# A change to a kernel

A Trainium2 kernel in raw Bass. Each change is traced through the code before it is run; then its result is given, and at the end why.

## The inputs

From the reference program:

~~~python
D_MODEL = 1024
BATCH = 1
SEQ = 256
DEPTH = 2
GRID_W = 64
CTX_LEN = 256
EPS = 1e-6
NEG_INF = -1e30
D_A = 1024
K_A = 3
N_HEADS = 8
N_KV = 2
HEAD_DIM = 128
GROUP = N_HEADS // N_KV
Q_W = N_HEADS * HEAD_DIM
KV_W = N_KV * HEAD_DIM
WINDOW = 128
BLOCK = 128
ROPE_THETA = 10000.0
D_C = 1024
K_C = 4
LRU_BLOCKS = 8
LRU_BS = D_C // LRU_BLOCKS
LRU_C = 8.0
D_D = 1024
K_D = 31
N_BRANCH = 4
D_FF = -(-8 * D_MODEL // (3 * 256)) * 256
SPLIT_SIZES = (D_A, D_A, D_A, Q_W, KV_W, KV_W, D_C, D_C, D_D, D_D, N_BRANCH * D_MODEL)
N_IN = 3 * D_A + Q_W + 2 * KV_W + 2 * D_C + 2 * D_D + N_BRANCH * D_MODEL
kernel_name = 'hybrid_parallel_dit_block'
_drawn_inputs = setup_inputs
def setup_inputs(seed: int = 0) -> dict:
    key = jax.random.key(seed)
    ks = iter(jax.random.split(key, 40))
    f32 = jnp.float32
    def nrm(shape, scale):
        return jax.random.normal(next(ks), shape, f32) * scale
    u = jax.random.uniform(next(ks), (DEPTH, 2, D_C), f32, 0.9, 0.999)
    s = u ** (1.0 / LRU_C)
    lam = jnp.log(s) - jnp.log1p(-s)
    return {
        'x': nrm((BATCH, SEQ, D_MODEL), 1.0),
        'c': nrm((BATCH, D_MODEL), 1.0),
        'ctx': nrm((BATCH, CTX_LEN, D_MODEL), 1.0),
        'c_ctx': nrm((D_MODEL,), 1.0),
        'w_mod': nrm((DEPTH, D_MODEL, 6 * D_MODEL), 0.5 * D_MODEL ** -0.5),
        'b_mod': nrm((DEPTH, 6 * D_MODEL), 0.02),
        'g_mix': 1.0 + nrm((DEPTH, D_MODEL), 0.02),
        'w_in': nrm((DEPTH, D_MODEL, N_IN), D_MODEL ** -0.5),
        'conv_a': nrm((DEPTH, K_A, D_A), K_A ** -0.5),
        'sink': nrm((DEPTH, N_HEADS), 0.5),
        'conv_c': nrm((DEPTH, K_C, D_C), K_C ** -0.5),
        'conv_c_b': nrm((DEPTH, D_C), 0.02),
        'lru_wa': nrm((DEPTH, 2, LRU_BLOCKS, LRU_BS, LRU_BS), LRU_BS ** -0.5),
        'lru_ba': nrm((DEPTH, 2, D_C), 0.02),
        'lru_wx': nrm((DEPTH, 2, LRU_BLOCKS, LRU_BS, LRU_BS), LRU_BS ** -0.5),
        'lru_bx': nrm((DEPTH, 2, D_C), 0.02),
        'lru_lam': lam,
        'conv_d': nrm((DEPTH, K_D, D_D), K_D ** -0.5),
        'conv_d_b': nrm((DEPTH, D_D), 0.02),
        'ln_d_g': 1.0 + nrm((DEPTH, D_D), 0.02),
        'ln_d_b': nrm((DEPTH, D_D), 0.02),
        'w_a_out': nrm((DEPTH, D_A, D_MODEL), D_A ** -0.5),
        'w_b_out': nrm((DEPTH, Q_W, D_MODEL), Q_W ** -0.5),
        'w_c_out': nrm((DEPTH, D_C, D_MODEL), D_C ** -0.5),
        'w_d_out': nrm((DEPTH, D_D, D_MODEL), D_D ** -0.5),
        'w_out': nrm((DEPTH, D_MODEL, D_MODEL), D_MODEL ** -0.5),
        'g_ffn': 1.0 + nrm((DEPTH, D_MODEL), 0.02),
        'w_ffn_in': nrm((DEPTH, D_MODEL, 2 * D_FF), D_MODEL ** -0.5),
        'w_ffn_out': nrm((DEPTH, D_FF, D_MODEL), D_FF ** -0.5),
        'g_final': 1.0 + nrm((D_MODEL,), 0.02),
    }
def setup_inputs(seed=0):
    import zlib
    import numpy as np
    out = dict(_drawn_inputs(seed))
    spreads = {}
    factors = {'g_mix': 3.714,
     'sink': 8.0,
     'lru_ba': 48.656,
     'lru_bx': 37.798,
     'conv_d_b': 38.489,
     'ln_d_g': 64.0,
     'ln_d_b': 64.0,
     'g_ffn': 7.502,
     'g_final': 8.419,
     'conv_c_b': 3.563}
    for name, (base, spread) in spreads.items():
        noise = np.random.default_rng([zlib.crc32(name.encode()), seed]).standard_normal(out[name].shape)
        drawn = base * np.exp(spread * noise) if base else spread * noise
        out[name] = jnp.asarray(drawn.astype(out[name].dtype))
    for name, factor in factors.items():
        out[name] = (out[name] * factor).astype(out[name].dtype)
    return out
~~~

## The kernel

This version passes the check below. Parts that the changes do not touch are left out, as marked.

~~~python
from contextlib import ExitStack
import numpy as np
import concourse.bass as bass
from concourse import mybir
P = 128
F32 = mybir.dt.float32
F32R = mybir.dt.float32r
ALU = mybir.AluOpType
ACT = mybir.ActivationFunctionType
AX = mybir.AxisListType
ds = bass.ds
DEPTH = 2
D = 1024
KC = D // P
NX = 256
NC = 256
NT = NX + NC
HEADS, KVH, HD = 8, 2, 128
# ... lines 19 to 26 left out
SLAB = KC * 2 * P
HALF = SLAB // 2
NMOD = 6 * KC // 2
MOD_FIRST = 2 * KC // 2
MOD_IN = {(0, "d_out"): (2, MOD_FIRST // 2, 2), (0, "w_out"): (2, MOD_FIRST // 2 + 4, 0), (0, "ff_in0"): (2, NMOD // 2, 0),
          (0, "ff_in1"): (1, NMOD // 2 + KC, 0)}
CONV_SHARES = {"c_out": (5, 5, 5, 5, 5, 5, 5, 3), "b_out": (4, 5, 5, 5, 5, 5, 5, 5), "a_cu": (4,) * 8, "a_b": (4, 4, 4, 3)}
CONV_EARLY = sum(CONV_SHARES["c_out"])
# ... lines 35 to 37 left out
    taps.insert(CONV_EARLY, (0, TAPS_D - 1))
    return taps
def conv_taps(stage, n):
    first = 0
    for name, shares in CONV_SHARES.items():
        if name == stage:
            first += sum(shares[:n])
# ... lines 45 to 51 stand in the diff
_cols, _at = {}, 0
for _name, _n in (("b_mod", 48), ("g_mix", 8), ("g_ffn", 8), ("conv_a", 24), ("conv_c", 32), ("conv_c_b", 8),
                  ("ba", 16), ("bx", 16), ("lam", 16), ("conv_d", 248), ("conv_d_b", 8), ("ln_g", 8), ("ln_b", 8),
                  ("g_final", 8), ("sink", 8)):
    _cols[_name] = _at
    _at += _n
NPRM = _at
STAGES = [("c_in", 8), ("kv", 2), ("q", 4), ("d_in", 8), ("c_out", 8), ("b_out", 8), ("a_cu", 8), ("a_b", 4),
          ("a_out", 8), ("d_out", 8), ("w_out", 4)]
# ... lines 61 to 63 left out
def pair_base(layer, stage):
    n = layer * LAYER_SLABS
    for name, k in STAGES:
        if name == stage:
            return n // 2
        n += k
    raise KeyError(stage)
# ... lines 71 to 79 left out
def build(nc, stream, modw, lruw, xT, cT, prm, rope, consts, outT):
    with ExitStack() as ctx:
# ... lines 82 to 85 left out
        X = sb("X", KC * NT)
        HH = sb("HH", KC * NT, F32R)
        HL = sb("HL", KC * NT, F32R)
        ZH = sb("ZH", KC * NT, F32R)
        ZL = sb("ZL", KC * NT, F32R)
        S = sb("S", KC * NT)
        G = sb("G", KC * GW)
        CD = sb("CD", KC * NT)
        PADA = sb("PADA", 2 * GW)
        RAW = sb("RAW", 2 * SLAB)
        WH = sb("WH", 2 * SLAB, F32R)
        WL = sb("WL", 2 * SLAB, F32R)
        TMP = sb("TMP", 7 * NT)
        PRM = sb("PRM", DEPTH * NPRM)
# ... lines 100 to 104 left out
        SILC = sb("SILC", 32 * KC)
# ... lines 106 to 112 left out
        PS = ctx.enter_context(nc.psum_tensor("PS", [P, 8, 512], F32))
        HB = LT[:, 32:64]
        EPSC, EPS4 = EPST[:, 0:1], EPST[:, 1:2]
        IDENT, ONES, ROT = CST[:, 0:P], CST[:, P:2 * P], CST[:, 2 * P:3 * P]
# ... lines 117 to 119 left out
        def tmp(i, a=0, b=NT):
            return TMP[:, i * NT + a:i * NT + b]
        KT = [tmp(0), tmp(1)]
        VT = [[TMP[:, (2 + c // 2) * NT + (c % 2) * 256 + kv * P:(2 + c // 2) * NT + (c % 2) * 256 + kv * P + P]
               for c in range(4)] for kv in range(KVH)]
        PR = [tmp(4), PADA[:, 0:NT]]
        PT = [tmp(5), PADA[:, NT:2 * NT]]
        QS = [[S[:, (2 + s) * NT + q * P:(2 + s) * NT + q * P + P] for q in range(4)] for s in range(2)]
# ... lines 128 to 137 left out
        def row(t, j, w=NT, a=0):
            return t[:, j * NT + a:j * NT + a + w] if isinstance(j, int) else t[:, ds(j * NT + a, w)]
# ... lines 140 to 143 left out
        def bank(b, w=NT, a=0):
            return PS[:, b, a:a + w]
# ... lines 146 to 153 left out
        hi_done = [sem(f"hi_done{s}") for s in range(2)]
        lo_done = [sem(f"lo_done{s}") for s in range(2)]
# ... lines 156 to 230 left out
        L = []
# ... lines 232 to 235 left out
        def all_out(e, l, stage):
            for s in range(2):
                e.wait_ge(slab_out[s], pair_base(l, stage) + 1)
        def read(e, l, stage):
            for s in range(2):
                e.wait_ge(tile_done[s], 2 * pair_base(l, stage))
        def out_of(e, l, stage, n):
            e.wait_ge(slab_out[n % 2], pair_base(l, stage) + n // 2 + 2)
# ... lines 244 to 248 left out
        def _(sp):
            def load(n, s):
                sp.dma_start(RAW[:, s * SLAB:(s + 1) * SLAB], slab_of(stream, n)).then_inc(raw_loaded[s], 16)
            def load_mod(n, s):
                sp.dma_start(CD[:, s * SLAB:(s + 1) * SLAB], slab_of(modw, n)).then_inc(mod_loaded[s], 16)
# ... lines 254 to 256 left out
            for j in range(2):
                part = slice(j * KC // 2 * NT, (j + 1) * KC // 2 * NT)
                sp.dma_start(X[:, part], xT[:, part]).then_inc(x_loaded[j], 16)
# ... lines 260 to 272 left out
            for l in range(DEPTH):
# ... lines 274 to 276 left out
                def loads(first, end, mods=0, use=0):
                    cuts = [pair_base(l, name) - 1 for name in ("d_in", "c_out", "b_out")]
                    edges = [first] + [x for x in cuts if first < x < end] + [end]
                    for lo, hi in zip(edges, edges[1:]):
                        moved = 8 if cuts[0] <= lo < cuts[1] else -8 if cuts[1] <= lo < cuts[2] else 0
                        with sp.Fori(lo, hi) as i:
                            for s in range(2):
                                sp.wait_ge(lo_done[s], 2 * (i + 1))
                                load(2 * i + (2 + s + moved), s)
                                for r in range(mods):
                                    slot = r if mods == 2 else s
                                    u = i + (use - first) if mods == 1 else 2 * i + (use - 2 * first + s)
                                    sp.wait_ge(mod_used[slot], u)
                                    load_mod(2 * u + slot, slot)
                at = pair_base(l, "c_in")
                for name in [k for ll, k in MOD_IN if ll == l]:
                    mods, use, skip = MOD_IN[l, name]
                    end = pair_base(l, name) + dict(STAGES)[name] // 2
                    start = pair_base(l, name) + skip
# ... lines 296 to 299 left out
                    loads(start, end, mods, use)
                    at = end
                loads(at, (l + 1) * LAYER_SLABS // 2 - (l == DEPTH - 1))
            sp.wait_ge(fin_v, 1 + KC)
            sp.dma_start(outT, CD[:, 0:KC * NX]).then_inc(out_stored, 16)
            sp.wait_ge(out_stored, 16)
        @block.gpsimd
        def _(pool):
            def low(m, s, h):
                pool.wait_ge(hi_done[s], 2 * m + (h + 1))
# ... lines 310 to 318 stand in the diff
                    first, halves = pair_base(l, name) + 1, 0 if name == "c_in" else 2 if l == 0 or name in POOL_WHOLE else 1
                    if halves == runs[-1][2]:
                        first = runs.pop()[0]
# ... lines 322 to 337 stand in the diff
                return nc.tensor.matmul(out, lhs, rhs, start=start, stop=stop)
            def begin(m, s, halves=2):
                pe.wait_ge(lo_done[s], 2 * m + halves)
                pe.wait_ge(slab_out[s], m + 1)
            def second_half(m, s):
                pe.wait_ge(lo_done[s], 2 * m + 2)
            def in_order(l, name, first):
                i = [x for x, _ in STAGES].index(name)
                if first:
                    l, name = (l, STAGES[i - 1][0]) if i else (l - 1, STAGES[-1][0])
                return l <= 0 or name in POOL_WHOLE
            def products(s, t, z, w, k, nk=KC):
                zh, zl = z
                out = bank(2 * s + t, w)
                a = s * SLAB + k * 2 * P + t * P
                wh, wl = WH[:, a:a + P], WL[:, a:a + P]
# ... lines 354 to 356 left out
            def slab(m, s, ops, nk=KC, before=None, mods=(), ready=None, order=(0, 1), halves=2):
                begin(m, s, halves)
                if ready is not None:
                    for k in range(nk):
                        pe.wait_ge(ready[0], (k + 1) * ready[1])
                        if k == KC // 2 and halves == 1:
                            second_half(m, s)
                        for t, (z, w) in enumerate(ops):
                            last = products(s, t, z, w, k, nk)
                            if k == nk - 1:
                                last.then_inc(tile_done[s], 1)
# ... lines 368 to 371 left out
                for j, t in enumerate(order):
                    z, w = ops[t]
                    for k in range(nk):
                        if before is not None and z is Z and (t == 0 or ops[0][0] is not Z):
                            before(k)
                        if j == 0 and k == KC // 2 and halves == 1:
                            second_half(m, s)
                        last = products(s, t, z, w, k, nk)
                    last.then_inc(tile_done[s], 1)
                    for slot, u in mods:
                        (mod_products, mod_columns)[j](slot, u)
            def stage(l, name, ops, nk=KC, before=None, pairs=None, ready=None):
                b = pair_base(l, name)
                first, end = pairs or (0, dict(STAGES)[name] // 2)
                mods, use, skip = MOD_IN.get((l, name), (0, 0, 0))
                def pair(i, start):
                    for s in range(2):
# ... lines 389 to 392 left out
                        slab(i + b, s, ops, nk, before if start == 0 else None, slots, ready if start == 0 and s == 0 else None,
                             halves=1 if in_order(l, name, start == 0) else 2)
                if first == 0:
                    pair(0, 0)
                    first = 1
                for lo, hi in [(first, skip), (skip, end)] if skip > first else [(first, end)]:
# ... lines 399 to 401 left out
            def mod_rows_of(slot, w):
                for k in range(KC):
                    g = k % 4
                    last = nc.tensor.matmul(PS[32 * g:32 * g + 32, 5 + slot, 0:2 * P], SILC[:, 32 * k:32 * k + 32],
                                            w[:, k * 2 * P:(k + 1) * 2 * P], start=k < 4, stop=k >= 4,
                                            tile_position=(0, 32 * g))
                last.then_inc(mod_used[slot], 1)
# ... lines 409 to 411 left out
            def mod_columns(slot, u):
                pe.wait_ge(mod_copied[slot], u + 1)
                at = 8 * u + (4 * slot - mod_base[0])
                for t in range(2):
                    last = mm(PS[:, 4, ds(at + 2 * t, 2)] if not isinstance(at, int) else PS[:, 4, at + 2 * t:at + 2 * t + 2],
                              MROW[slot][:, t * P:(t + 1) * P], SEL, True, True)
                last.then_inc(mod_cols, 1)
            H, Z = (HH, HL), (ZH, ZL)
            mod_base = [0]
            pe.wait_ge(par_loaded, 32)
            def square_sums(l, nm, w, tiles_):
                for k in tiles_:
                    pe.wait_ge(L[l][nm + "_a"].sem if l < DEPTH else fin_a, k + 1)
                    last = mm(bank(7, w), ONES, row(S, k, w), k == 0, k == KC - 1)
                return last
            def stage_and_sums(l, name, nk, before, after, nm, w, wo):
                b = pair_base(l, name)
                for n in range(4):
# ... lines 430 to 432 left out
                    slab(i + b, s, [(Z, wo), (Z, wo)], nk, before if n == 0 else None, slots,
                         halves=1 if in_order(l, name, i == 0) else 2)
                pe.wait_ge(L[after][nm + "_s"].sem if after < DEPTH else fin_s, KC - 3)
                mm(bank(7, w), ONES, row(S, 0, w), True, False)
                square_sums(after, nm, w, range(KC - 2, KC)).then_inc(L[after][nm + "_p"].sem if after < DEPTH else fin_p, 1)
            def squares(l, nm, w):
                for k in range(KC):
                    pe.wait_ge(L[l][nm + "_a"].sem, k + 1)
                    last = mm(bank(7, w), ONES, row(S, k, w), k == 0, k == KC - 1)
                last.then_inc(L[l][nm + "_p"].sem, 1)
# ... lines 443 to 454 left out
            for l in range(DEPTH):
# ... lines 456 to 461 left out
                def gates(n):
# ... lines 463 to 465 left out
                    for g in range(4):
                        last = mm(bank(4 + g), CD[:, n * NT + g * P:n * NT + (g + 1) * P], tmp(n % 2), True, True)
                    last.then_inc(a["ci_p"].sem, 1)
# ... lines 469 to 484 left out
                for c in range(NT // P):
                    out = PS[:, 2 + c // 2, (c % 2) * 2 * P:(c % 2 + 1) * 2 * P]
                    for k in range(KC):
# ... lines 488 to 491 left out
                        last = mm(out, HL[:, h0:h0 + P], WH[:, w0:w0 + 2 * P], False, k == KC - 1)
                    if c % 2:
                        last.then_inc(tile_done[1], 1)
# ... lines 495 to 505 left out
                def scores(n, u, kv, s):
                    if u == 0:
                        pe.wait_ge(a["di_qs"].sem, n + 1)
                    if u < 2:
                        last = mm(bank(4 + u), QS[s][u], KT[kv], True, True)
                    else:
                        for q in range(2):
                            last = mm(bank(6, NC, q * NC), QS[s][2 + q],
                                      KT[kv][:, NX:NT], True, True)
                    last.then_inc(a["di_s"].sem, 1)
                def turn(n, u):
                    pe.wait_ge(dv.sem, dv.at(n, f"q{u}"))
                    for q in range(4):
                        last = nc.tensor.transpose(bank(4 + u, P, q * P), PR[u % 2][:, q * P:(q + 1) * P], IDENT)
                    last.then_inc(dp.sem, 1)
                def weigh(n, u, kv):
                    pe.wait_ge(da.sem, da.at(n, f"t{u}"))
                    if u < 2:
                        for q in range(4):
                            last = mm(bank(7, P, u * P), VT[kv][q], PT[u][:, q * P:(q + 1) * P], q == 0, q == 3)
                    else:
                        for q in range(2):
                            for r in range(2):
                                last = mm(bank(7, P, NX + q * P), VT[kv][2 + r],
                                          PT[0][:, (2 * q + r) * P:(2 * q + r + 1) * P], r == 0, r == 1)
                    last.then_inc(dp.sem, 1)
                for n in range(HEADS):
                    kv, s = n // (HEADS // KVH), n % 2
# ... lines 534 to 542 left out
                    for x, steps in parts + [("", 2 * KC)]:
                        for done in range(done, steps):
# ... lines 545 to 547 left out
                            last = products(s, t, H, W, k)
                            if k == KC - 1:
                                last.then_inc(tile_done[s], 1)
# ... lines 551 to 556 left out
                stage(l, "c_out", [(H, W), (Z, W)], before=lambda k: pe.wait_ge(a["ci_l"].sem, k + 1), pairs=(0, 3))
# ... lines 558 to 560 left out
                stage(l, "b_out", [(H, W), (Z, W)], before=lambda k: pe.wait_ge(a["bz_l"].sem, a["bz_l"].at(k, "z")))
# ... lines 562 to 567 left out
                for k in range(KC):
                    last = mm(bank(4, W), ONES, row(CD, k, W), k == 0, k == KC - 1)
                last.then_inc(lp.sem, 1)
                stage(l, "a_out", [(H, W), (Z, W)], pairs=(1, 2))
                pe.wait_ge(la.sem, la.at(0, f"q{KC - 1}"))
                for k in range(KC):
                    last = mm(seqs(bank(5, W), seqs_of(l)), ONES, padded(k, seqs_of(l)), k == 0, k == KC - 1)
                last.then_inc(lp.sem, 1)
# ... lines 576 to 583 left out
                stage_and_sums(l, "w_out", KC, lambda k: pe.wait_ge(a["ws_v"].sem, k + 1), l, "n2", W, W)
# ... lines 585 to 593 left out
        def _(act):
            def fn(out, in_, f, **kw):
                return nc.scalar.activation(out, in_, f, **kw)
            def high(m, s):
                act.wait_ge(raw_loaded[s], 16 * m + 16)
                for h in range(2):
                    x = slice(s * SLAB + h * HALF, s * SLAB + (h + 1) * HALF)
                    fn(WH[:, x], RAW[:, x], ACT.Copy).then_inc(hi_done[s], 1)
# ... lines 602 to 612 left out
            def stage(l, name, body, high_first=True, some=None):
                b, pairs = pair_base(l, name), dict(STAGES)[name] // 2
                last = (l, name) == (DEPTH - 1, STAGES[-1][0])
# ... lines 616 to 629 left out
                lo, hi = some or (0, pairs - last)
                for start, end in [(lo, skip), (skip, hi)] if skip > lo else [(lo, hi)]:
                    with act.Fori(start, end) as i:
                        for s in range(2):
                            one(i, s, start=start)
                if last:
                    for s in range(2):
                        one(pairs - 1, s, more=False)
            def norm_squares(l, nm, w, tiles_):
                for k in tiles_:
                    fn(row(S, k, w) if k else bank(7, w), row(X, k, w), ACT.Square)\
                        .then_inc(L[l][nm + "_a"].sem if l < DEPTH else fin_a, 1)
            def stage_and_squares(l, name, after, nm, w):
                b, end = pair_base(l, name), (l, name) == (DEPTH - 1, STAGES[-1][0])
                mods, use, skip = MOD_IN.get((l, name), (0, 0, 0))
                table(ACT.Sqrt)
                for n in range(4):
# ... lines 647 to 649 left out
                    if n < (2 if end else 3):
                        tiles(i + b, s)
                        high(i + b + 1, s)
                    first = L[l][residual_of(name) + "_v"]
                    act.wait_ge(first.sem, first.at(n, "x0"))
# ... lines 655 to 657 left out
            def norm_root(l, nm, c_all):
                na, np_ = L[l][nm + "_a"].sem, L[l][nm + "_p"].sem
                act.wait_ge(np_, 1)
                fn(tmp(0, 0, c_all * NX), bank(7, c_all * NX), ACT.Sqrt, scale=1.0 / D, bias=EPSC).then_inc(na, 1)
            def norm_high(l, nm, shift, c_all):
                na, nv = L[l][nm + "_a"].sem, L[l][nm + "_v"].sem
# ... lines 664 to 670 stand in the diff
                    act.wait_ge(L[l - 1]["lam_v"].sem, len(L[l - 1]["lam_v"].names))
                ls = L[l]["lam_a"].sem
                fn(LT[:, 0:16], par(l, "lam", 0, 16), ACT.Abs).then_inc(ls, 1)
                act.wait_ge(ls, 1)
                fn(LT[:, 16:32], LT[:, 0:16], ACT.Exp, scale=-1.0).then_inc(ls, 1)
            act.wait_ge(in_loaded, 16)
            fn(SG[:, :], CIN[:, :], ACT.Sigmoid).then_inc(sigmoid_c, 1)
            for k in range(KC):
                act.wait_ge(x_loaded[k // (KC // 2)], 16)
                fn(row(S, k), row(X, k), ACT.Square).then_inc(L[0]["n1_a"].sem, 1)
# ... lines 681 to 689 left out
            for l in range(DEPTH):
# ... lines 691 to 693 left out
                if l > 0:
                    norm_root(l, "n1", 2)
                    high(pair_base(l, "c_in"), 1)
# ... lines 697 to 701 left out
                b = pair_base(l, "c_in")
# ... lines 703 to 791 left out
                def stage_q(n, s):
                    fn(row(S, 2 + s, W), row(CD, n, W), ACT.Copy).then_inc(a["di_qs"].sem, 1)
                def d_in(n, s, m, more=True):
# ... lines 795 to 852 left out
                def a_cu(n, s, m):
# ... lines 854 to 857 left out
                    if l:
                        fn(row(S, n, W, NX), bank(6 + s, W), ACT.Copy).then_inc(sa.sem, 1)
                stage(l, "a_cu", a_cu)
                def a_b(n, s, m):
# ... lines 862 to 886 left out
                for s in range(2):
# ... lines 888 to 890 left out
                    if s:
                        act.wait_ge(tile_done[s], 2 * b + 1)
                        for k in range(KC - 1):
                            out_of(act, l, "d_out", k)
                            fn(row(ZH, k, W), row(S, k, W), ACT.Copy).then_inc(a["ws_a"].sem, 1)
# ... lines 896 to 903 left out
                fn(row(ZH, KC - 1, W), row(S, KC - 1, W), ACT.Copy).then_inc(a["ws_a"].sem, 1)
# ... lines 905 to 925 left out
        def _(dve):
            V = nc.vector
            def tt(out, x, y, op):
                return V.tensor_tensor(out, x, y, op)
            def stt(out, x, sc, y, op0, op1):
                return V.scalar_tensor_tensor(out, x, sc, y, op0, op1)
            def ts(out, x, s1, s2, op0, op1=None):
                return V.tensor_scalar(out, x, s1, s2, op0, op1) if op1 is not None else V.tensor_scalar(out, x, s1, None, op0)
            MUL, ADD, SUB, MAX = ALU.mult, ALU.add, ALU.subtract, ALU.max
            def stage(l, name, body, some=None):
                b, pairs = pair_base(l, name), dict(STAGES)[name] // 2
                last = (l, name) == (DEPTH - 1, STAGES[-1][0])
# ... lines 938 to 948 left out
            def low(m, s):
                dve.wait_ge(hi_done[s], 2 * m + 2)
                x = slice(s * SLAB + HALF, (s + 1) * SLAB)
                tt(WL[:, x], RAW[:, x], WH[:, x].bitcast(F32), SUB).then_inc(lo_done[s], 1)
            def z_low(n, w, src):
                return tt(row(ZL, n, w), src, row(ZH, n, w).bitcast(F32), SUB)
            def decay_rates(l):
# ... lines 956 to 961 left out
                V.reciprocal(z, k0).then_inc(lv.sem, 1)
                dve.wait_ge(lv.sem, lv.at(0, "inv"))
                tt(z, z, y, MUL).then_inc(lv.sem, 1)
                dve.wait_ge(lv.sem, lv.at(0, "z"))
                tt(z2, z, z, MUL).then_inc(lv.sem, 1)
                dve.wait_ge(lv.sem, lv.at(0, "z2"))
                ts(k0, z2, 1.0 / 15, None, MUL).then_inc(lv.sem, 1)
                for j in range(6, 0, -1):
                    dve.wait_ge(lv.sem, lv.at(0, f"p{j}"))
                    stt(k0, k0, 1.0 / (2 * j + 1), z2, ADD, MUL).then_inc(lv.sem, 1)
                dve.wait_ge(lv.sem, lv.at(0, "p0"))
                stt(k0, k0, 1.0, z, ADD, MUL).then_inc(lv.sem, 1)
                dve.wait_ge(lv.sem, lv.at(0, "log"))
                stt(k0, k0, 2.0, pos, MUL, ADD).then_inc(lv.sem, 1)
# ... lines 976 to 980 left out
            V.memset(EPSC, EPS).then_inc(eps_set, 1)
            V.memset(EPS4, 4 * EPS).then_inc(eps_set, 1)
            V.memset(SILC[:, :], 0.0).then_inc(eps_set, 1)
            dve.wait_ge(eps_set, 3)
            dve.wait_ge(sigmoid_c, 1)
            tt(SILC[:, :].rearrange("p (k c) -> p k c", c=32)[:, :, 0:2], CIN[:, :].rearrange("p (k c) -> p k c", c=2),
               SG[:, :].rearrange("p (k c) -> p k c", c=2), MUL).then_inc(silu_c, 1)
            dve.wait_ge(par_loaded, 32)
            for l in range(DEPTH):
# ... lines 990 to 995 left out
                def modulation(lo, hi, cols, names, which, g, off):
                    dve.wait_ge(mod_cols, cols)
                    for c in range(2):
                        tt(MOD[:, c * 48 + lo:c * 48 + hi], PS[:, 4, 0:96].rearrange("p (n c) -> p c n", c=2)[:, c, lo:hi],
                           par(l, "b_mod", lo, hi - lo), ADD).then_inc(mv.sem, 1)
                    dve.wait_ge(mv.sem, mv.at(0, names[0]))
                    for c in range(2 if names[1] else 0):
                        stt(AMP[:, (2 * which + c) * KC:(2 * which + c + 1) * KC],
                            MOD[:, c * 48 + off:c * 48 + off + KC], 1.0, par(l, g, 0, KC), ADD, MUL).then_inc(mv.sem, 1)
                    if names[1]:
                        dve.wait_ge(mv.sem, mv.at(0, names[1]))
                ts(BD2[:, :], par(l, "conv_d_b", 0, KC), 2.0, None, MUL).then_inc(mv.sem, 1)
# ... lines 1008 to 1014 stand in the diff
                        dve.wait_ge(x_loaded[s], 16)
                    inverse_root("n1", 2)
                    for s in range(2):
                        dve.wait_ge(mod_used[s], 2)
                    rows = G[:, :].rearrange("p (k n) -> p k n", n=GW)
                    V.memset(rows[:, :, 0:PAD], 0.0).then_inc(slab_out[0], 1)
                    V.memset(rows[:, :, PAD + NX:PAD + NX + 2 * PAD], 0.0)
                    V.memset(rows[:, :, GW - PAD:GW], 0.0).then_inc(slab_out[1], 1)
                modulation(0, 16, MOD_FIRST if l == 0 else (l + 1) * NMOD, ("m1", "a1"), 0, "g_mix", 8)
                if l > 0:
                    modulation(16, 32, (l + 1) * NMOD, ("m3", None), 1, "g_ffn", 32)
                    modulation(32, 48, (l + 1) * NMOD, ("m5", "a3"), 1, "g_ffn", 32)
                def norm(nm, which, shift, c_all):
# ... lines 1028 to 1040 stand in the diff
                    for k in range(KC):
                        if k + 1 < KC:
                            scaled(k + 1)
# ... lines 1044 to 1057 stand in the diff
                        src, w = src_at(k - taps // 2), par(l, name, n + 8 * k)
                        if k == 0 and first_bias is not None:
                            ins = ts(o, src, w, first_bias, MUL, ADD)
                        elif k == 0:
                            ins = ts(o, src, w, None, MUL)
                        else:
                            ins = stt(o, src, w, o, MUL, ADD)
# ... lines 1065 to 1068 left out
                def lows(n):
                    s, m = n % 2, b + n // 2
                    for h in range(2):
                        dve.wait_ge(hi_done[s], 2 * m + (h + 1))
                        x = slice(s * SLAB + h * HALF, s * SLAB + (h + 1) * HALF)
                        tt(WL[:, x], RAW[:, x], WH[:, x].bitcast(F32), SUB).then_inc(lo_done[s], 1)
                def front(n):
# ... lines 1076 to 1087 left out
                    stt(padded(n, C), seqs(tmp(4, 0, W), C), 1.0 / GELU_A, seqs(bank(2 * s + 1, W), C), ADD, MUL).then_inc(fv.sem, 1)
                def gelu(n):
                    s = n % 2
                    dve.wait_ge(fa.sem, fa.at(n, "th"))
                    stt(padded(n, C), seqs(tmp(4, 0, W), C), 1.0, seqs(bank(2 * s + 1, W), C), ADD, MUL).then_inc(slab_out[s], 1)
                def weights(n):
                    for d in range(2):
                        dve.wait_ge(aa.sem, aa.at(n, f"i{d}"))
                        u, i = tmp(n % 2), lru(n, 2 * d + 1)
                        stt(seqs(i, 2), seqs(i, 2), 1.0, seqs(u, 2) if d else ctx_first(u), ADD, MUL).then_inc(av.sem, 1)
                def rests(n):
                    for d in range(2):
                        dve.wait_ge(aa.sem, aa.at(n, f"e{d}"))
                        stt(lru(n, 2 * d), lru(n, 2 * d), 1.0, lru(n, 4 + d), ADD, MUL).then_inc(av.sem, 1)
                def scans(n):
                    for d in range(2):
                        dve.wait_ge(a["ci_s"].sem, a["ci_s"].at(n, f"s{d}"))
                        tt(lru(n, 2 * d + 1), lru(n, 2 * d + 1), lru(n, 2 * d), MUL).then_inc(ar.sem, 1)
                    for d in range(2):
# ... lines 1107 to 1110 left out
                        V.tensor_tensor_scan(h, c, x, 0.0, MUL, ADD).then_inc(ar.sem, 1)
                def outputs(n):
                    dve.wait_ge(ar.sem, ar.at(n, "h1"))
                    tt(seqs(lru(n, 0, W), C), ctx_first(lru(n, 4))[:, 0:C], seqs(lru(n, 5, W), C), ADD).then_inc(ar.sem, 1)
                    dve.wait_ge(ar.sem, ar.at(n, "rec"))
                    dve.wait_ge(slab_out[n % 2], b + n // 2 + 2)
                    stt(seqs(lru(n, 5, W), C), seqs(lru(n, 0, W), C), 0.25, padded(n, C), MUL, MUL).then_inc(ar.sem, 1)
# ... lines 1118 to 1142 left out
                def gated(which, first=False, at=0):
                    def body(n, s, m):
                        sa = a[which + "_a"]
                        dve.wait_ge(sa.sem, sa.at(n, "sg"))
                        if first:
                            tt(row(S, n, W), tmp(at + s, 0, W), bank(2 * s + 1, W), MUL).then_inc(slab_out[s], 1)
                        else:
                            sv = a[which + "_v"]
                            dve.wait_ge(slab_out[1 - s], m + (1 + s))
                            tt(bank(7, W), tmp(s, 0, W), bank(2 * s + 1, W), MUL).then_inc(sv.sem, 1)
                            dve.wait_ge(sv.sem, sv.at(n, "t"))
                            tt(row(S, n, W), row(S, n, W), bank(7, W), ADD).then_inc(slab_out[s], 1)
                    return body
                def rotated(sa, sv, sp_, n, s, out):
                    for t in range(2):
                        dve.wait_ge(sa.sem, sa.at(n, f"x{t}" if "x0" in sa.names else f"c{t}"))
                        tt(out(t), bank(2 * s + t, NX), COS, MUL).then_inc(*((slab_out[s], 1) if t else (sv.sem, 1)))
                    turned(sv, sp_, n, s, out)
                def turned(sv, sp_, n, s, out):
                    for t in range(2):
                        dve.wait_ge(sp_.sem, sp_.at(n, f"r{t}"))
                        tt(bank(4 + 2 * s + t, NX), bank(4 + 2 * s + t, NX), SIN, MUL).then_inc(sv.sem, 1)
                        dve.wait_ge(sv.sem, sv.at(n, f"b{t}"))
                        tt(out(t), out(t), bank(4 + 2 * s + t, NX), ADD).then_inc(sv.sem, 1)
                b = pair_base(l, "kv")
                kv = a["kv_v"]
                dve.wait_ge(rope_loaded, 16)
                for t in range(2):
# ... lines 1171 to 1174 left out
                    tt(KT[t][:, 0:NX], KR[t][:, 0:NX], COS, MUL).then_inc(kv.sem, 1)
# ... lines 1176 to 1179 left out
                V.tensor_copy(tmp(3), bank(3)).then_inc(slab_out[1], 1)
# ... lines 1181 to 1185 left out
                def d_in_slab(n, s, m):
# ... lines 1187 to 1218 left out
                    stt(padded(n, C), padded(n, C), 1.0, seqs(bank(2 * s, W), C), ADD, MUL).then_inc(slab_out[s], 1)
# ... lines 1220 to 1242 left out
                    conv_d(conv_taps("c_out", n))
# ... lines 1244 to 1252 left out
                for n in range(KC):
                    s, m, taps = n % 2, b + n // 2, conv_taps("b_out", n)
# ... lines 1255 to 1260 left out
                    tt(part, tmp(s, 0, W), bank(2 * s + 1, W), MUL).then_inc(slab_out[s], 1)
                    conv_d(taps[-1:])
                    dve.wait_ge(slab_out[s], m + 2)
                    tt(row(S, n, W), row(S, n, W), part, ADD).then_inc(a["bo_v"].sem, 1)
                V.memset(PADA[:, :], 0.0).then_inc(a["pad_v"].sem, 1)
                dve.wait_ge(a["pad_v"].sem, 1)
                b = pair_base(l, "a_cu")
                for n in range(KC):
# ... lines 1269 to 1277 left out
                    for k in range(TAPS_A):
# ... lines 1279 to 1281 left out
                        (stt(o, src, w, o, MUL, ADD) if k else ts(o, src, w, None, MUL)).then_inc(sv.sem, 1)
# ... lines 1283 to 1288 left out
                for n in range(KC // 2):
# ... lines 1290 to 1293 left out
                    if l:
                        dve.wait_ge(a["ac_a"].sem, a["ac_a"].at(2 * n + 1, "zs"))
                        for t in range(2):
                            tt(bank(6 + t, W), bank(2 * s + t, W), row(S, 2 * n + t, W, NX), MUL).then_inc(sv.sem, 1)
                    else:
# ... lines 1299 to 1301 left out
                        for t in range(2):
                            dve.wait_ge(sv.sem, sv.at(n, f"e{t}"))
                            tt(tmp(2 * s + t, 0, W), bank(2 * s + t, W), tmp(2 * s + t, 0, W), MUL).then_inc(sv.sem, 1)
# ... lines 1305 to 1314 left out
                for k in range(KC):
                    tt(row(CD, k, W), row(CD, k, W), bank(4, W), SUB).then_inc(lv.sem, 1)
                stage(l, "a_out", gated("ao"), some=(1, 2))
                dve.wait_ge(la.sem, la.at(0, "rms"))
                V.reciprocal(bank(4, W), tmp(5, 0, W)).then_inc(lv.sem, 1)
                dve.wait_ge(lv.sem, lv.at(0, "rstd"))
                def ln_gate(k):
                    dve.wait_ge(la.sem, la.at(0, f"g{k}"))
                    stt(row(CD, k, W), row(CD, k, W), par(l, "ln_b", k), bank(5 + k % 2, W), ADD, MUL)\
                        .then_inc(lv.sem, 1)
                for k in range(KC):
                    stt(row(CD, k, W), row(CD, k, W), par(l, "ln_g", k), bank(4, W), MUL, MUL).then_inc(lv.sem, 1)
# ... lines 1327 to 1329 left out
                stage(l, "a_out", gated("ao"), some=(2, 4))
# ... lines 1331 to 1334 left out
                b = pair_base(l, "d_out") + 3
                for s in range(2):
                    if s:
                        for k in range(KC - 1):
                            dve.wait_ge(a["ws_a"].sem, k + 1)
                            z_low(k, W, row(S, k, W)).then_inc(a["ws_v"].sem, 1)
                    dve.wait_ge(tile_done[s], 2 * b + 2)
                    gated("do")(6 + s, s, b)
                    if l == DEPTH - 1 and s == 0:
                        low(b + 1, s)
# ... lines 1345 to 1347 left out
                z_low(KC - 1, W, row(S, KC - 1, W)).then_inc(a["ws_v"].sem, 1)
                if l == DEPTH - 1:
                    low(b + 1, 1)
                def residual(n, s, gt, t):
                    ins = []
                    for c in range(C):
                        x = row(X, 2 * n + t, NX, c * NX)
                        g = MOD[:, ds(2 * n + (t + gt + 48 * c), 1)] if not isinstance(n, int) else \
                            MOD[:, 2 * n + t + gt + 48 * c:2 * n + t + gt + 48 * c + 1]
                        ins.append(stt(x, bank(2 * s + t, NX, c * NX), g, x, MUL, ADD))
# ... lines 1358 to 1361 left out
                def added_and_summed(name, gt, after, nm):
                    b, last = pair_base(l, name), (l, name) == (DEPTH - 1, STAGES[-1][0])
                    half = a[residual_of(name) + "_v"].sem
                    sq, part = (L[after][nm + "_a"].sem, L[after][nm + "_s"].sem) if after < DEPTH else (fin_a, fin_s)
                    for n in range(KC // 2):
                        s, m = n % 2, b + n // 2
                        for k in range(max(1, 2 * n - 2), 2 * n):
                            dve.wait_ge(sq, k + 1)
                            if k > 1:
                                dve.wait_ge(part, k - 1)
                            tt(row(S, 0, W) if k == KC - 3 else bank(7, W), bank(7, W), row(S, k, W), ADD).then_inc(part, 1)
                        dve.wait_ge(tile_done[s], 2 * m + 1)
# ... lines 1374 to 1387 stand in the diff
                        dve.wait_ge(fa.sem, fa.at(n, "sg"))
                        tt(tmp(2 + s, 0, W), tmp(s, 0, W), bank(2 * s, W), MUL).then_inc(fv.sem, 1)
                        dve.wait_ge(fv.sem, fv.at(n, "p"))
                        dve.wait_ge(slab_out[1 - s], m + (1 + s))
                        tt(bank(7, W), tmp(2 + s, 0, W), bank(2 * s + 1, W), MUL).then_inc(fv.sem, 1)
                        dve.wait_ge(fa.sem, fa.at(n, "zh"))
                        z_low(n, W, bank(7, W)).then_inc(slab_out[s], 1)
                    stage(l, f"ff_in{f}", ff_in)
                    all_out(dve, l, f"ff_out{f}")
                    if f == len(FF_PARTS) - 1 and l + 1 < DEPTH:
# ... lines 1398 to 1402 left out
                    if (l, f) != (DEPTH - 1, len(FF_PARTS) - 1):
                        all_out(dve, l, f"ff_in{f + 1}") if f + 1 < len(FF_PARTS) else all_out(dve, l + 1, "c_in")
            dve.wait_ge(fin_a, KC + 1)
            V.reciprocal(tmp(1, 0, NX), tmp(0, 0, NX)).then_inc(fin_v, 1)
            dve.wait_ge(fin_v, 1)
            for k in range(KC):
                stt(CD[:, k * NX:(k + 1) * NX], row(X, k, NX), par(0, "g_final", k), tmp(1, 0, NX), MUL, MUL)\
                    .then_inc(fin_v, 1)
def slab_tiles(w, c0, c1=None, r0=0):
# ... lines 1412 to 1416 left out
    return out.reshape(P, SLAB)
def layer_stream(w_in, w_a, w_b, w_c, w_d, w_out, w_fi, w_fo):
    at = dict(zip(("a_b", "a_c", "a_u", "q", "k", "v", "r_g", "r_u", "d_v", "d_g", "gl"),
# ... lines 1420 to 1424 left out
    def branch(w, n):
        for j in range(KC):
            c = at["gl"] + n * D + j * P
            g, y = (slab_tiles(x, a, a).reshape(P, KC, 2, P)[:, :, 0] for x, a in ((w_in, c), (w, j * P)))
            s.append(np.stack([g, y], axis=2).reshape(P, SLAB))
# ... lines 1430 to 1437 left out
    s.extend(slab_tiles(w_in, at["a_b"] + 2 * j * P) for j in range(KC // 2))
    branch(w_a, 0)
    branch(w_d, 3)
    s.extend(slab_tiles(w_out, 2 * j * P) for j in range(KC // 2))
    first = 0
    for n in FF_PARTS:
        s.extend(slab_tiles(w_fi, (first + j) * P, ff + (first + j) * P) for j in range(n))
        s.extend(slab_tiles(w_fo[first * P:(first + n) * P], 2 * j * P) for j in range(KC // 2))
        first += n
# ... lines 1447 to 1498 left out
~~~

## The check

Each version is built for the chip and then run in the instruction-level simulator with its race detector on. The run must end, and the outputs must be finite and agree with the reference within bounds. A version can fail by a data race, a semaphore race, a deadlock, NaN or inf, wrong values, a read of memory that it has not written, or a refusal by the build. The simulator fills memory that was never written with NaN and refuses most reads of bytes that still belong to an earlier tile.

## Change 1, to the kernel above

~~~diff
--- before.py
+++ after.py
@@ -45,7 +45,7 @@
             return conv_order()[first:first + shares[n]]
         first += sum(shares)
     raise KeyError(stage)
-POOL_WHOLE = ("c_in", "kv", "q", "d_in", "c_out", "b_out", "a_cu", "a_b", "a_out")
+POOL_WHOLE = ("c_in", "kv", "q", "d_in", "c_out", "b_out", "a_cu", "a_b", "a_out", "w_out")
 GELU_C = 0.7978845608028654
 GELU_A = 0.044715
 NEG = -1e30
@@ -310,9 +310,9 @@
                 a, b = s * SLAB + h * HALF, s * SLAB + (h + 1) * HALF
                 nc.gpsimd.tensor_tensor(WL[:, a:b], RAW[:, a:b], WH[:, a:b].bitcast(F32), ALU.subtract)\
                     .then_inc(lo_done[s], 1)
-            for h in range(2):
-                low(0, 0, h)
-            after_norm = [pair_base(1, "c_in")] + [pair_base(l, "ff_in0") for l in range(DEPTH)]
+            for s in range(2):
+                for h in range(2):
+                    low(0, s, h)
             runs = [(0, 1, 0)]
             for l in range(DEPTH):
                 for name, n in STAGES:
@@ -322,16 +322,10 @@
                     runs.append((first, pair_base(l, name) + 1 + n // 2, halves))
             runs[-1] = (runs[-1][0], DEPTH * LAYER_SLABS // 2, runs[-1][2])
             for first, end, halves in [r for r in runs if r[2]]:
-                cuts = sorted({first, end} | {x for m in after_norm for x in (m, m + 1) if first < x < end})
-                for lo, hi in zip(cuts, cuts[1:]):
-                    if lo in after_norm:
+                with pool.Fori(first, end) as m:
+                    for s in range(2):
                         for h in range(halves):
-                            low(lo, 0, h)
-                    else:
-                        with pool.Fori(lo, hi) as m:
-                            for s in range(2):
-                                for h in range(halves):
-                                    low(m, s, h)
+                            low(m, s, h)
         @block.tensor
         def _(pe):
             def mm(out, lhs, rhs, start, stop):
@@ -664,7 +658,7 @@
                 for k in range(KC):
                     for c in range(c_all):
                         act.wait_ge(nv, 1 + k * c_all + c + 1)
-                        fn(row(HH, k, NX, c * NX), row(S, k, NX, c * NX), ACT.Identity,
+                        fn(row(HH, k, NX, c * NX), bank(2 + 2 * (k % 2) + c, NX), ACT.Identity,
                            bias=MOD[:, c * 48 + shift + k:c * 48 + shift + k + 1]).then_inc(na, 1)
             def decay(l):
                 if l > 0:
@@ -1008,7 +1002,7 @@
                 def inverse_root(nm, c_all):
                     na, nv = a[nm + "_a"].sem, a[nm + "_v"].sem
                     dve.wait_ge(na, KC + 1)
-                    V.reciprocal(tmp(1, 0, c_all * NX), tmp(0, 0, c_all * NX)).then_inc(nv, 1)
+                    V.reciprocal(bank(7, c_all * NX), tmp(0, 0, c_all * NX)).then_inc(nv, 1)
                     dve.wait_ge(nv, 1)
                 if l == 0:
                     for s in range(2):
@@ -1028,13 +1022,15 @@
                     na, nv, nh = a[nm + "_a"].sem, a[nm + "_v"].sem, a[nm + "_h"].sem
                     def scaled(k):
                         for c in range(c_all):
-                            stt(row(S, k, NX, c * NX), row(X, k, NX, c * NX),
+                            if k > 1:
+                                dve.wait_ge(nh, (k - 2) * c_all + c + 1)
+                            stt(bank(2 + 2 * (k % 2) + c, NX), row(X, k, NX, c * NX),
                                 AMP[:, (2 * which + c) * KC + k:(2 * which + c) * KC + k + 1],
-                                tmp(1, c * NX, (c + 1) * NX), MUL, MUL).then_inc(nv, 1)
+                                bank(7, NX, c * NX), MUL, MUL).then_inc(nv, 1)
                     def lows(k):
                         for c in range(c_all):
                             dve.wait_ge(na, KC + 1 + k * c_all + c + 1)
-                            stt(row(HL, k, NX, c * NX), row(S, k, NX, c * NX),
+                            stt(row(HL, k, NX, c * NX), bank(2 + 2 * (k % 2) + c, NX),
                                 MOD[:, c * 48 + shift + k:c * 48 + shift + k + 1],
                                 row(HH, k, NX, c * NX).bitcast(F32), ADD, SUB).then_inc(nh, 1)
                     scaled(0)
@@ -1044,14 +1040,7 @@
                         lows(k)
                 if l > 0:
                     inverse_root("n1", 2)
-                def second_lows(name):
-                    m = pair_base(l, name)
-                    for h in range(2):
-                        dve.wait_ge(hi_done[1], 2 * m + (h + 1))
-                        x = slice(SLAB + h * HALF, SLAB + (h + 1) * HALF)
-                        tt(WL[:, x], RAW[:, x], WH[:, x].bitcast(F32), SUB).then_inc(lo_done[1], 1)
                 norm("n1", 0, 0, 2)
-                second_lows("c_in")
                 def conv(out, src_at, n, c, name, taps, step, first_bias=None, some=None):
                     o = seqs(out, c)
                     for k in some or range(taps):
@@ -1374,14 +1363,13 @@
                         residual(n, s, gt, 0)[-1].then_inc(half, 1)
                         dve.wait_ge(tile_done[s], 2 * m + 2)
                         residual(n, s, gt, 1)[-1].then_inc(slab_out[s], 1)
-                        if l == DEPTH - 1 and n < (2 if last else 3):
+                        if l == DEPTH - 1 and name not in POOL_WHOLE and n < (2 if last else 3):
                             low(m + 1, s)
                 added_and_summed("w_out", 16, l, "n2")
                 if l == 0:
                     modulation(32, 48, NMOD, ("m5", "a3"), 1, "g_ffn", 32)
                 inverse_root("n2", C)
                 norm("n2", 1, 24, C)
-                second_lows("ff_in0")
                 for f in range(len(FF_PARTS)):
                     fa, fv = a[f"fi{f}_a"], a[f"fi{f}_v"]
                     def ff_in(n, s, m):
~~~

### Trace

1. Hunks in order.
   - `POOL_WHOLE` gains `"w_out"`. It feeds `runs`, `in_order` and a new DVE condition.
   - Pool prologue: `low(0, s, h)` for both slots, and `after_norm` goes.
   - Pool run loop: one `Fori(first, end)` with both slots, touching `WL` and `lo_done`.
   - `norm_high`: ScalarE input moves from `S` to `bank(2 + 2 * (k % 2) + c)`.
   - `inverse_root`: result moves from `tmp(1)` to bank 7.
   - `norm`: `scaled` and `lows` use banks 2 to 5 and bank 7, with a new wait on `nh`.
   - `second_lows` and its two calls go.
   - `added_and_summed`: `low(m + 1, s)` only when the name is not in `POOL_WHOLE`.

2. Who produces each `WL` slab now? A run for a stage starts at `pair_base + 1` and ends at `pair_base + 1 + n // 2`, so it includes pair 0 of the next stage.
   - Pair 0: Pool does four halves, giving `lo_done[0]` = 2 and `lo_done[1]` = 2. The VectorE call that gave slot 1 its two is removed.
   - Layer 0, kv to the last ff_out: halves is 2 and the run ends with pair `pair_base(1, "c_in")` included. Both slots come from Pool, and `second_lows("c_in")` for layer 1 is gone.
   - Pair `ff_in0` of layer 0 lies inside that same run. Each slot again gets exactly two increments.

3. Layer 1 around w_out, with b = `pair_base(1, "w_out")`.
   - Pair b belongs to d_out's run, halves 1. Pool does h = 0, and the printed d_out code still does `low(b + 1, s)` for s = 0 and `low(b + 1, 1)`, which is half 1 of w_out's pair 0. Two increments per slot.
   - Pairs b+1 and b+2 (ff_in0's first) are w_out's run, now halves 2. The old VectorE lows at n = 0, 1, 2 covered (b+1,0), (b+1,1), (b+2,0); all three are dropped by `name not in POOL_WHOLE`. Slot 1 of b+2 came from `second_lows`, also gone.
   - Pair b+3 starts ff_in0's run, halves 1, with VectorE's share unchanged. `ff_out` is not in `POOL_WHOLE`, so its `low` remains.
   The totals stay at two per pair and slot, with neither a gap nor a double.

4. Can PE now begin too early? `in_order` returns true for w_out pair 1 and for ff_in0 pair 0 in layer 1, so `begin` waits `2 * m + 1` and `second_half` waits `2 * m + 2` at k = 4. Both increments now come from Pool alone, h = 0 first. HALF covers k 0 to 3, matching that cut. Pool cores may run ahead of each other between instructions, but each increment is attached to its own instruction and fires at completion across all cores. For w_out pair 0, `in_order` looks at d_out, which is false in layer 1, so it waits for both halves.

5. Could increments of two engines on `lo_done[1]` mix across pairs? VectorE's c_in `lows` for pair 1 needs `hi_done[1] >= 3`, hence ACT's cast of pair 1, hence `raw_loaded`, hence SP's `lo_done[s] >= 2 * (i + 1)` = 2 at i = 0. Pool's two are in before VectorE can add one. The same chain separates b from b+1 and b+2 from b+3.

6. Is `WL` slot 1 free when Pool writes early? Pool waits `hi_done[1] >= 2 * m + h + 1`. For c_in of layer 1, ACT runs `high(pair_base(l, "c_in"), 1)` after `norm_root`, which waited `np_`, signalled by PE after its last slab of the previous stage. PE's reads are therefore over. The corresponding ff_in0 cast is on unprinted lines. Its position relative to `hi_done` is unchanged by the diff, and the removed VectorE code used that same wait.

7. Can Pool block? Its queue waits only on `hi_done`. `low(0, 1, h)` waits for ACT's cast of pair 0 slot 1, which depends on a load and not on a Pool result. Nothing after it in Pool's queue is needed for that cast. No cycle appears.

8. Norm banks, layer 0 n1, c_all = 2. k = 0: VectorE writes 2, 3. k = 1: 4, 5. k = 2: 2, 3, after `nh >= 1` and `nh >= 2`.
   - ACT reads (0,0) at `nv >= 2`, and (0,1) at `nv >= 3`, in banks 2 and 3.
   - VectorE `lows(0)` reads bank 2 only at `na >= KC + 2`, after ACT finished bank 2. At that time ACT may read bank 3.
   - `scaled(2)` c = 0 rewrites bank 2 after `lows(0)` c = 0 completed, which implies ACT's read is done.
   - Last trip: `scaled(7)` c = 1 waits `nh >= 5*2+2` = 12, which is `lows(5)` c = 1, the last user of bank 5. `lows(7)` waits `na` = 9+15+1 = 25 at the end, and ACT emits 9+16 = 25.
   With c_all = 1 the banks are 2 and 4; k = 2 waits `nh >= 1`, k = 7 waits 6. ACT and VectorE never hold one bank together.

9. Does bank 4 hold modulation columns still needed? `mod_columns` writes `PS[:, 4, ...]`, and scaled(1) overwrites it.
   - n1, layer 0: `modulation(0, 16, MOD_FIRST, ...)` waits `mod_cols >= 8` and reads first. The next products are under d_out.
   - n2, layer 0: `modulation(32, 48, NMOD, ...)` precedes `inverse_root` and `norm`. Columns 16:32 feed w_out's residual with `gt` 16, so their read came earlier, though that line is unprinted.
   - Layer 1 columns are made in ff_in0 and ff_in1 of layer 0, after n2, and all three modulations stand before layer 1's n1 norm.
   Nothing live is destroyed.

10. Bank 5 holds mod rows for slot 0. `mod_columns` waits `mod_copied` before its increment, so `mod_cols` complete means ACT has copied them. The next `mod_rows_of` in ff_in0 comes with a slab whose tiles need H, after the `ready` waits for every k. The exact lines of that branch are left out, but the printed loop waits before each k.

11. PE against banks 2 to 5 during the norm: slot 0 products go to banks 0 and 1 with `ready` per k. Slot 1 uses banks 2 and 3, but follows in PE's queue after the wait for `nh` complete, when both ACT and VectorE reads are over. Earlier contents are w_out or ff_out sums; VectorE's residual reads fed the squares behind `na >= KC + 1`.

12. Bank 7: ACT's Sqrt reads it and increments `na` to KC + 1; `inverse_root` waits for that, then writes. PE sums ended at `np_`. Scaled reads follow `nv >= 1`. The next writers are PE `gates`, which need c_in results, and VectorE itself in ff_in. No overlap.

13. Operand legality: `scaled` has X in SBUF and bank 7 in PSUM; `lows` has one PSUM and one SBUF input. The Trainium skill's page on PSUM allows VectorE one PSUM tensor input, and requires 4-byte writes; these are fp32. Every width is at most 512 columns, one bank. VectorE writes leave the accumulate bits, yet the next matmuls there begin with start set.

14. Removed users of `S` and `tmp(1)`: `norm_high` and `lows` both switched, and `fin` writes its own `tmp(1)`. Semaphore counts on `nv`, `na`, `nh` are unchanged. The arithmetic is identical in fp32.

15. Weighed together, no fault was found. The riskiest new access is `scaled(k)` rewriting a bank that ACT read two trips earlier, closed by `dve.wait_ge(nh, (k - 2) * c_all + c + 1)`. Remaining doubt is in unprinted lines that might rely on the dropped VectorE waits. The forecast is a pass.

Verdict before the run: it passes the check (chance of passing: 87 in 100).

### Result

The version passed the check. It also gave the right result on a Trainium2 chip.

## Why change 1 passed

A near version failed with a data race:

~~~text
PsumBankConflict: PSUM bank conflict (core 0): Activation READ(PS) and the earlier DVE WRITE(PS) both use PSUM bank 2, partitions 0-31, and nothing orders them: the earlier instruction is DVE instruction #33 and engine Activation is only synchronized with DVE instructions through #32.
[cut]
~~~

From that version to this one:

~~~diff
--- before.py
+++ after.py
@@ -659,5 +659,5 @@
                     for c in range(c_all):
                         act.wait_ge(nv, 1 + k * c_all + c + 1)
-                        fn(row(HH, k, NX, c * NX), bank(2 + k % 2, NX, c * NX), ACT.Identity,
+                        fn(row(HH, k, NX, c * NX), bank(2 + 2 * (k % 2) + c, NX), ACT.Identity,
                            bias=MOD[:, c * 48 + shift + k:c * 48 + shift + k + 1]).then_inc(na, 1)
             def decay(l):
@@ -1025,5 +1025,5 @@
                             if k > 1:
                                 dve.wait_ge(nh, (k - 2) * c_all + c + 1)
-                            stt(bank(2 + k % 2, NX, c * NX), row(X, k, NX, c * NX),
+                            stt(bank(2 + 2 * (k % 2) + c, NX), row(X, k, NX, c * NX),
                                 AMP[:, (2 * which + c) * KC + k:(2 * which + c) * KC + k + 1],
                                 bank(7, NX, c * NX), MUL, MUL).then_inc(nv, 1)
@@ -1031,5 +1031,5 @@
                         for c in range(c_all):
                             dve.wait_ge(na, KC + 1 + k * c_all + c + 1)
-                            stt(row(HL, k, NX, c * NX), bank(2 + k % 2, NX, c * NX),
+                            stt(row(HL, k, NX, c * NX), bank(2 + 2 * (k % 2) + c, NX),
                                 MOD[:, c * 48 + shift + k:c * 48 + shift + k + 1],
                                 row(HH, k, NX, c * NX).bitcast(F32), ADD, SUB).then_inc(nh, 1)
~~~

The easiest place to break is the norm's move of its intermediate from `S` into PSUM. ScalarE and VectorE work there in step, and ScalarE starts on `(k, c)` as soon as `nv` reaches `1 + k * c_all + c + 1`. With `c_all` = 2 it reads `(0, 0)` at `nv >= 2`, when VectorE may be writing `(0, 1)`.

The index `bank(2 + 2 * (k % 2) + c, NX)` puts these in banks 2 and 3, and the next k in 4 and 5. Rewriting a bank in `scaled(k)`, two trips after its last use, waits for `nh >= (k - 2) * c_all + c + 1`. That increment comes from `lows`, itself behind ScalarE's `na`, so both readers are done.

The near version used `bank(2 + k % 2, NX, c * NX)`: both c shared one bank in disjoint columns. The message has Activation reading bank 2, ordered through DVE #32, while DVE #33 writes it; likely these are the read of `(0, 0)` and the write of `(0, 1)`.

The deciding rule is from the Trainium skill's page on PSUM, and the message agrees: two engines may not be in one bank and quadrant unordered, whatever the columns. The near version on a chip: not run.

The slab changes hold because each pair and slot still gets two `lo_done` increments, both from one engine and half 0 first wherever PE starts at the first of them.

The trace in hindsight. The forecast was right. Step 8 decided it: it separated banks 2 to 5 by k and c, and took the rewrite through `nh` back to `na`. Its values recount: `nv` 2 and 3, `nh` 12 for `scaled(7)` c = 1, `na` 25 at the end. Steps 2 and 3 rightly account for every dropped `second_lows` and `low`. Steps 6, 9 and 10 rested partly on left-out lines: the ff_in0 cast, the layer 0 read of columns 16:32, and the mod-row branch. Step 11's `ready` argument and step 13's start flags also lean on unprinted calls and lines. The passing check and the right chip result leave no sign of a fault in those places.

To carry over. When an intermediate passed between ScalarE and VectorE moves from SBUF to PSUM, check order per bank and quadrant instead of per column: each piece one engine reads while the other writes the next needs its own bank or quadrant, and each bank's reuse must be ordered after both readers.
